# A change to a kernel

A Trainium2 kernel in raw Bass. Each change is traced through the code before it is run; then its result is given, and at the end why.

## The inputs

From the reference program:

~~~python
D_MODEL = 1024
BATCH = 1
SEQ = 1024
DEPTH = 1
DEC_BATCH = 8
DEC_SEQ = 4
PAST_LEN = 8192
PAGE_SIZE = 128
MLA_HEADS = 8
Q_RANK = 384
KV_RANK = 256
NOPE_DIM = 64
ROPE_DIM = 32
V_DIM = 64
ROPE_THETA = 10000.0
SOFTMAX_SCALE = (NOPE_DIM + ROPE_DIM) ** -0.5
Q_BLOCK = 128
RWKV_HEADS = 8
RWKV_HEAD = 64
RWKV_DIM = RWKV_HEADS * RWKV_HEAD
W_LORA = 64
A_LORA = 64
G_LORA = 128
SHIFT_DIM = 3 * RWKV_DIM + W_LORA + A_LORA + G_LORA
GN_EPS = 64e-5
IN_DIM = Q_RANK + KV_RANK + ROPE_DIM + SHIFT_DIM + 2 * D_MODEL
IN_SPLITS = (Q_RANK, Q_RANK + KV_RANK, Q_RANK + KV_RANK + ROPE_DIM, Q_RANK + KV_RANK + ROPE_DIM + SHIFT_DIM)
RWKV_SPLITS = (RWKV_DIM, 2 * RWKV_DIM, 3 * RWKV_DIM, 3 * RWKV_DIM + W_LORA, 3 * RWKV_DIM + W_LORA + A_LORA)
FFN_DIM = 2816
PLE_DIM = 256
NORM_EPS = 1e-6
kernel_name = "mla_rwkv7_gated_macaron_decode_step"
~~~

The reference program's inputs, by name, type and shape:

~~~text
x_prompt: float32 [1, 1024, 1024]
x_sample: float32 [8, 4, 1024]
p_prompt: float32 [1, 1, 1024, 256]
p_sample: float32 [1, 8, 4, 256]
cache_ckv: float32 [1, 640, 128, 256]
cache_kpe: float32 [1, 640, 128, 32]
state_wkv: float32 [1, 8, 8, 64, 64]
state_shift: float32 [1, 8, 1792]
page_table: int32 [8, 64]
ffn1_pre_g: float32 [1, 1024]
ffn1_wg: float32 [1, 1024, 2816]
ffn1_wu: float32 [1, 1024, 2816]
ffn1_wd: float32 [1, 2816, 1024]
ffn1_post_g: float32 [1, 1024]
mix_pre_g: float32 [1, 1024]
w_in: float32 [1, 1024, 4512]
q_norm_g: float32 [1, 384]
w_uq: float32 [1, 384, 768]
kv_norm_g: float32 [1, 256]
w_uk: float32 [1, 256, 8, 64]
w_uv: float32 [1, 256, 8, 64]
w_oa: float32 [1, 512, 1024]
rwkv_mu: float32 [1, 1792]
rwkv_w0: float32 [1, 512]
rwkv_w_up: float32 [1, 64, 512]
rwkv_a0: float32 [1, 512]
rwkv_a_up: float32 [1, 64, 512]
rwkv_g_up: float32 [1, 128, 512]
rwkv_k_k: float32 [1, 512]
rwkv_k_a: float32 [1, 512]
rwkv_r_k: float32 [1, 8, 64]
rwkv_ln_w: float32 [1, 512]
rwkv_ln_b: float32 [1, 512]
w_ob: float32 [1, 512, 1024]
w_out: float32 [1, 1024, 1024]
mix_post_g: float32 [1, 1024]
ffn2_pre_g: float32 [1, 1024]
ffn2_wg: float32 [1, 1024, 2816]
ffn2_wu: float32 [1, 1024, 2816]
ffn2_wd: float32 [1, 2816, 1024]
ffn2_post_g: float32 [1, 1024]
ple_pre_g: float32 [1, 1024]
w_ple_gate: float32 [1, 1024, 1024]
w_ple_proj: float32 [1, 256, 1024]
ple_post_g: float32 [1, 1024]
~~~

## The kernel

This version passes the check below. Parts that the changes do not touch are left out, as marked.

~~~python
from contextlib import ExitStack
import numpy as np
import concourse.bass as bass
from concourse import mybir
F32 = mybir.dt.float32
F32R = mybir.dt.float32r
I32 = mybir.dt.int32
ALU = mybir.AluOpType
ACT = mybir.ActivationFunctionType
AX = mybir.AxisListType
P = 128
D_MODEL, SEQ, DEC_BATCH, DEC_SEQ = 1024, 1024, 8, 4
T_DEC = DEC_BATCH * DEC_SEQ
T = SEQ + T_DEC
NTB, TB = 3, T // 3
NTILE = 9
KC = D_MODEL // P
FFN_DIM = 2816
NF = FFN_DIM // P
MLA_HEADS, Q_RANK, KV_RANK, NOPE, ROPE, V_DIM = 8, 384, 256, 64, 32, 64
QK = NOPE + ROPE
SOFTMAX_SCALE = QK ** -0.5
PAGE, N_PAGES = 128, 64
LAT = KV_RANK + ROPE
RWKV_DIM = 512
NPAIR = RWKV_DIM // P
CHUNK = 32
GN_EPS, NORM_EPS = 64e-5, 1e-6
N_RW, N_GATE = 14, 16
U_RW, U_GATE, U_CQ, U_CKV, U_KPE = 0, 14, 30, 33, 35
N_IN = 36
# ... lines 32 to 35 left out
    def enter_context(self, cm):
        got = super().enter_context(cm)
        if isinstance(got, bass.SemaphoreHandle):
            self.used.append(got.num)
        return got
# ... lines 41 to 56 left out
def wait(eng, sem, value):
    if isinstance(value, int) and value <= 0:
        return
    eng.wait_ge(sem, value)
# ... lines 61 to 66 left out
        self.env, self.chunks, self.dim = env, chunks, dim
        def sb(n, shape):
            return ctx.enter_context(nc.sbuf_tensor(f"{name}_{n}", shape, F32))
        def sem(n):
            return ctx.enter_context(nc.semaphore(f"{name}_{n}"))
# ... lines 72 to 137 left out
def ffn_phase(nc, env, name, x, g_col, wgu, wd):
    NS = NF // 2
    LOOP_FROM, LOOP_TO = 3, NS - 1
    with Phase(nc) as ctx:
        def sb(n, shape, dt=F32):
            return ctx.enter_context(nc.sbuf_tensor(f"{name}_{n}", shape, dt))
        def sem(n):
            return ctx.enter_context(nc.semaphore(f"{name}_{n}"))
# ... lines 146 to 198 left out
        def _(sp):
            def step(s, sv):
                for u in units(s):
                    wait(sp, lo_done, nth(s, u) - (1 if u == 0 and sv > 0 else 2 if sv == NS else 3))
                    src = wgu[bass.ds(s * 4 + u, 1)] if u < 4 else wd[bass.ds(s * 2 + (u - 6), 1)]
# ... lines 204 to 365 left out
    def __init__(self, nc, ctx, name, src, cols, per=1):
        self.per = per
        def sb(n, dt):
            return ctx.enter_context(nc.sbuf_tensor(f"{name}_{n}", [P, 2, cols], dt))
        def sem(n):
            return ctx.enter_context(nc.semaphore(f"{name}_{n}"))
        self.src = src
# ... lines 373 to 399 left out
def input_projection_phase(nc, env, x, g_col, w_units, proj):
    with Phase(nc) as ctx:
        def sb(n, shape, dt=F32):
            return ctx.enter_context(nc.sbuf_tensor(f"in_{n}", shape, dt))
        def sem(n):
            return ctx.enter_context(nc.semaphore(f"in_{n}"))
# ... lines 406 to 413 left out
        unit_out = sem("unit_out")
# ... lines 415 to 483 left out
def residual_phase(nc, env, name, x, g_col, coef, res, h_out):
    with Phase(nc) as ctx:
        def sem(n):
            return ctx.enter_context(nc.semaphore(f"{name}_{n}"))
        old = ctx.enter_context(nc.sbuf_tensor(f"{name}_old", [P, KC, T], F32))
# ... lines 489 to 533 left out
def merge_phase(nc, env, x, oa_dram, yb_dram, proj, w_units):
    HC, NI = KC // 2, KC // 2
    with Phase(nc) as ctx:
        def sb(n, shape, dt=F32):
            return ctx.enter_context(nc.sbuf_tensor(f"mg_{n}", shape, dt))
        def sem(n):
            return ctx.enter_context(nc.semaphore(f"mg_{n}"))
        src, gates = x, x[:, 0:4, :].rearrange("p (k a) t -> p k a t", k=2)
# ... lines 542 to 642 left out
def embedding_phase(nc, env, x, g_col, w_units, pemb):
    PC, NI = 2, KC // 2
    with Phase(nc) as ctx:
        def sb(n, shape, dt=F32):
            return ctx.enter_context(nc.sbuf_tensor(f"pl_{n}", shape, dt))
        def sem(n):
            return ctx.enter_context(nc.semaphore(f"pl_{n}"))
# ... lines 650 to 706 left out
        def _(pe):
            pe.wait_ge(u_lo_ready, KC)
            pe.wait_ge(p_lo_ready, 1)
            for n in range(KC):
                wu.ready(pe, n // 2, n % 2)
                for b in range(NTB):
# ... lines 713 to 715 left out
                    wu.product(pe, ps[:, m % 2, 0, 0:TB], n % 2, 0, KC, u_hi, u_lo, t)
                    wu.product(pe, ps[:, m % 2, 1, 0:TB], n % 2, KC, PC, p_hi, p_lo, t)\
                        .then_inc(wu.used, 1)
# ... lines 719 to 725 stand in the diff
    with Phase(nc) as ctx:
        def sb(n, shape, dt=F32):
            return ctx.enter_context(nc.sbuf_tensor(f"ma_{n}", shape, dt))
        def sem(n):
            return ctx.enter_context(nc.semaphore(f"ma_{n}"))
        cq, ckv, kpe = sb("cq", [P, QC, T]), sb("ckv", [P, RC, T]), sb("kpe", [P, T])
        uq, uk, uv = sb("uq", [P, QC, H * QK]), sb("uk", [P, RC, H * NOPE]), sb("uv", [P, RC, H * V_DIM])
        uk_t = sb("uk_t", [NOPE, H, KV_RANK])
        cs = sb("cs", [QK, 2, T])
        rot_w = sb("rot_w", [QK, ROPE])
        turn = sb("turn", [QK, T])
# ... lines 737 to 740 left out
        psb = ctx.enter_context(nc.psum_tensor("ma_psb", [P, NTB, 512], F32))
# ... lines 742 to 745 left out
        q_done, q_out, rot_done, turned, cosed, roped = (sem(n) for n in
# ... lines 747 to 756 left out
        def _(sp):
            sp.dma_start(cq[:, :, :], proj[U_CQ:U_CQ + QC].rearrange("c p t -> p c t")).then_inc(act_in, 16)
            sp.dma_start(ckv[:, :, :], proj[U_CKV:U_CKV + RC].rearrange("c p t -> p c t")).then_inc(act_in, 16)
            sp.dma_start(kpe[:, :], proj[U_KPE]).then_inc(act_in, 16)
            for dst, src in ((uq[:, :, :], w_uq), (uk[:, :, :], w_uk), (uv[:, :, :], w_uv),
                             (uk_t[:, :, :], w_uk_t), (cs[:, :, :], rope[0]), (rot_w[:, :], rope[1])):
                sp.dma_start(dst, src).then_inc(w_in, 16)
# ... lines 764 to 774 left out
        def _(act):
# ... lines 776 to 782 left out
            for h in range(H):
                act.wait_ge(q_done, h + 1)
                act.activation(chunks3(q_t[:, h, :]), psa[0:QK, :, 0:TB], ACT.Copy).then_inc(q_out, 1)
            for h in range(H):
                act.wait_ge(k_done, h + 1)
                act.activation(k_t[0:NOPE, h, :].rearrange("p (a t) -> p a t", a=2), psa[0:NOPE, 0:2, :],
                               ACT.Copy).then_inc(k_out, 1)
        @block.vector
        def _(dve):
# ... lines 792 to 801 left out
            dve.wait_ge(nk.sq_ready, RC)
# ... lines 803 to 806 left out
            for n in range(NR):
# ... lines 808 to 810 left out
                dve.tensor_tensor(chunks3(turn[NOPE:QK, :]), psb[NOPE:QK, :, 0:TB],
                                  chunks3(cs[NOPE:QK, 1, :]), ALU.mult).then_inc(turned, 1)
                dve.tensor_tensor(x, x, cs[NOPE:QK, 0, :], ALU.mult).then_inc(cosed, 1)
                dve.wait_ge(cosed, n + 1)
                dve.wait_ge(turned, n + 1)
                dve.tensor_tensor(x, x, turn[NOPE:QK, :], ALU.add).then_inc(roped, 1)
            dve.wait_ge(rows_done, 1)
# ... lines 818 to 831 stand in the diff
                dve.wait_ge(v_done, t + 1)
                dve.tensor_copy(v[:, t, :], psn[:, t % 2, :]).then_inc(v_out, 1)
        @block.gpsimd
        def _(pool):
            pool.wait_ge(roped, NR)
            for h in range(H):
                pool.tensor_copy(k_t[NOPE:QK, h, :], kpe[NOPE:QK, 0:SEQ]).then_inc(kpe_spread, 1)
        @block.tensor
        def _(pe):
# ... lines 841 to 847 left out
            def rotate(n):
                src = q_t[:, n, :] if n < H else kpe[0:QK, :]
                if n < H:
                    pe.wait_ge(q_out, n + 1)
                wait(pe, turned, n)
# ... lines 853 to 867 left out
            pe.wait_ge(ckv_scaled, RC)
            pe.wait_ge(q_out, H)
# ... lines 870 to 877 left out
            for c in range(RC):
                pe.transpose(psn[0:T_DEC, 0, c * P:(c + 1) * P], ckv[:, c, SEQ:], env.ident[:, :])
            pe.wait_ge(roped, NR)
# ... lines 881 to 890 stand in the diff
            for t in range(SEQ // P):
                wait(pe, v_out, t - 1)
                for c in range(RC):
                    mm = pe.matmul(psn[:, t % 2, :], ckv[:, c, t * P:(t + 1) * P], uv[:, c, :],
                                   start=(c == 0), stop=(c == RC - 1))
                mm.then_inc(v_done, 1)
def prompt_attention_phase(nc, env, q_t, k_t, v, mask, oa_dram):
    H, NB = MLA_HEADS, SEQ // P
    with Phase(nc) as ctx:
        def sb(n, shape, dt=F32):
            return ctx.enter_context(nc.sbuf_tensor(f"pa_{n}", shape, dt))
        def sem(n):
            return ctx.enter_context(nc.semaphore(f"pa_{n}"))
        diag_mask = sb("mask", [P, P])
# ... lines 905 to 909 left out
        ps_s = ctx.enter_context(nc.psum_tensor("pa_s", [P, 2, SEQ], F32))
        ps_t = ctx.enter_context(nc.psum_tensor("pa_t", [P, 2, 512], F32))
        ps_o = ctx.enter_context(nc.psum_tensor("pa_o", [P, 512], F32))
# ... lines 913 to 915 left out
        exped, t_done, t_out = sem("exped"), sem("t_done"), sem("t_out")
        pv_done, inv_done, o_out, ot_done, ot_out = (sem(n) for n in
# ... lines 918 to 934 left out
        def _(pe):
# ... lines 936 to 956 left out
            def weighted(n):
# ... lines 958 to 965 left out
            def turn_out(qb):
# ... lines 967 to 1016 left out
        def _(act):
            def exponent(n):
# ... lines 1019 to 1023 left out
                act.activation(prob[:, k, 0:(qb + 1) * P], ps_s[:, k, 0:(qb + 1) * P], ACT.Exp,
                               bias=nmax[:, k:k + 1], scale=SOFTMAX_SCALE,
                               accum_out=rsum[:, qb, h:h + 1]).then_inc(exped, 1)
            def copy_out(qb):
                act.wait_ge(ot_done, qb + 1)
                wait(act, stored[qb % 2], 16 * (qb // 2))
                act.activation(o_t[:, qb % 2, :, :], ps_ot[:, :].rearrange("p (c t) -> p c t", c=4),
                               ACT.Copy).then_inc(ot_out, 1)
            exponent(0)
            for n, (qb, h) in enumerate(items):
                if n + 1 < len(items):
                    exponent(n + 1)
                for m in range(first_group[n], last_group[n] + 1):
                    _, g, w = groups[m]
                    act.wait_ge(t_done, m + 1)
                    wait(act, pv_done, n - 1)
                    act.activation(prob_t[:, n % 2, g * 512:g * 512 + w * P], ps_t[:, m % 2, 0:w * P],
                                   ACT.Copy).then_inc(t_out, 1)
# ... lines 1042 to 1052 stand in the diff
        def sem(n):
# ... lines 1054 to 1077 stand in the diff
            ("shifted", "exped", "sum1", "sum_all", "inv_done"))
# ... lines 1079 to 1085 stand in the diff
            body(2, 0, 1)
            with eng.Fori(1, NB // 2 - 1) as i:
                body(i * 2 + 1, 1, i * 2)
# ... lines 1089 to 1111 stand in the diff
            sp.wait_ge(head_out, 1)
            sp.dma_start(oa_dram[:, :, SEQ:], o_t[:, :, :]).then_inc(stored, 16)
# ... lines 1114 to 1147 stand in the diff
                              mask[:, :].rearrange("p (a n) -> p a n", a=1).broadcast_to([DEC_SEQ, NB, NQ]),
# ... lines 1149 to 1188 stand in the diff
                            .then_inc(sum1, 1)
                if b is not None:
                    scores_out(b, k, NG - 1)
# ... lines 1192 to 1200 stand in the diff
                        inv[:, :].rearrange("p (a n) -> p a n", a=1).broadcast_to([P, RC, NQ]),
                        ALU.mult).then_inc(o_out, 1)
            phases(dve, body)
            dve.wait_ge(head_done, 1)
            for half in range(2):
                r = slice(half * V_DIM, (half + 1) * V_DIM)
                ins = dve.tensor_copy(o_t[r, :, :], ps_s[r, half, 0:4 * T_DEC].rearrange("p (c t) -> p c t", c=4))
# ... lines 1208 to 1273 stand in the diff
                r = slice((h % 2) * V_DIM, (h % 2 + 1) * V_DIM)
                o = (h // 2) * T_DEC
                for c in range(RC):
                    mm = pe.matmul(ps_s[r, h % 2, o:o + T_DEC], uv[:, c, h * V_DIM:(h + 1) * V_DIM],
# ... lines 1278 to 1284 left out
def shift_mix(nc, dve, padded, diff, out, mu, sems, n):
# ... lines 1286 to 1294 left out
    dve.scalar_tensor_tensor(out=out[:, 0:SEQ], in0=diff[:, 0:SEQ], scalar=mu, in1=cur_p,
                             op0=ALU.mult, op1=ALU.add).then_inc(sems[1], 1)
    dve.scalar_tensor_tensor(out=o_s, in0=d_s, scalar=mu, in1=cur_s,
                             op0=ALU.mult, op1=ALU.add).then_inc(sems[1], 1)
def load_padded(sp, padded, proj, unit, shift, sem):
    tail = padded[:, SEQ + 1:].rearrange("p (b t) -> p b t", t=DEC_SEQ + 1)
    sp.dma_start(padded[:, 1:SEQ + 1], proj[U_RW + unit, :, 0:SEQ]).then_inc(sem, 16)
# ... lines 1302 to 1305 left out
def lora_phase(nc, env, lw, lg, proj, shift, mu_lora, new_shift):
    with Phase(nc) as ctx:
        def sem(n):
            return ctx.enter_context(nc.semaphore(f"lo_{n}"))
# ... lines 1310 to 1313 left out
        zeroed, loaded, diffed, mixed = sem("zeroed"), sem("loaded"), sem("diffed"), sem("mixed")
# ... lines 1315 to 1342 left out
        def sb(n, shape):
            return ctx.enter_context(nc.sbuf_tensor(f"rw_{n}", shape, F32))
# ... lines 1345 to 1350 left out
def prepare_pair_phase(nc, env, pr, p, proj, shift, params, par, lora_w, lw, lg, not_start):
    with Phase(nc) as ctx:
        def sb(n, shape=(P, T)):
            return ctx.enter_context(nc.sbuf_tensor(f"pp{p}_{n}", list(shape), F32))
        def sem(n):
            return ctx.enter_context(nc.semaphore(f"pp{p}_{n}"))
# ... lines 1357 to 1360 left out
        kk, kk2, inv = sb("kk"), sb("kk2"), sb("inv")
# ... lines 1362 to 1365 left out
        loaded, w_in, zeroed = sem("loaded"), sem("w_in"), sem("zeroed")
        diffed, mixed = sem("diffed"), sem("mixed")
        w_done, a_done, g_done, n_done = sem("w_done"), sem("a_done"), sem("g_done"), sem("n_done")
        sg_done, a_out, g_out, sq_done, n_floor, n_log, inv_done = (sem(n) for n in
# ... lines 1370 to 1483 left out
def delta_rule_phase(nc, env, pr, p, masks, state_in, wkv_prompt, wkv_sample):
    LEVELS = 4
    with Phase(nc) as ctx:
        def sb(n, shape):
            return ctx.enter_context(nc.sbuf_tensor(f"dr{p}_{n}", shape, F32))
        def sem(n):
            return ctx.enter_context(nc.semaphore(f"dr{p}_{n}"))
        GT = 3
# ... lines 1492 to 1498 left out
        trans, add = sb("trans", [P, GT, 8, P]), sb("add", [P, GT, 8, P])
# ... lines 1500 to 1524 left out
        by = {"turn": by_act, "seed": by_act, "nv": by_act, "gh": by_act}
# ... lines 1526 to 1576 left out
        def _(act):
            for n, (kind, t, a) in enumerate(jobs):
# ... lines 1579 to 1582 left out
                if kind == "turn":
# ... lines 1584 to 1586 left out
                    dst, src = tok[:, own(t), :, :], bank.rearrange("p (a n) -> p a n", a=4)
                elif kind == "seed":
                    dst, src = xx[:, own(t), 0:2, :], bank[:, 0:256].rearrange("p (a n) -> p a n", a=2)
                elif kind == "nv":
                    dst, src = nv[:, own(t), :], bank[:, 0:P]
                else:
                    dst, src = gh[:, own(t), :, :], bank[:, 0:256].rearrange("p (a n) -> p a n", a=2)
# ... lines 1594 to 1765 left out
def finish_pair_phase(nc, env, pr, p, par, yb_dram):
    with Phase(nc) as ctx:
        def sb(n):
            return ctx.enter_context(nc.sbuf_tensor(f"fp{p}_{n}", [P, T], F32))
        def sem(n):
            return ctx.enter_context(nc.semaphore(f"fp{p}_{n}"))
        sq, inv, bonus = sb("sq"), sb("inv"), sb("bonus")
# ... lines 1773 to 1801 left out
        def _(dve):
# ... lines 1803 to 1809 left out
            dve.tensor_tensor(pr.y[:, :], pr.y[:, :], inv[:, :], ALU.mult).then_inc(scaled, 1)
            dve.wait_ge(scaled, 1)
            dve.tensor_scalar(pr.y[:, :], pr.y[:, :], par[:, PAR_LNW:PAR_LNW + 1], par[:, PAR_LNB:PAR_LNB + 1],
                              ALU.mult, ALU.add).then_inc(affine, 1)
            dve.wait_ge(affine, 1)
            dve.wait_ge(bonus_done, 1)
            dve.tensor_tensor(pr.y[:, :], pr.y[:, :], bonus[:, :], ALU.add).then_inc(summed, 1)
# ... lines 1817 to 1823 left out
def load_constants(nc, copies):
    with Phase(nc) as ctx:
        constants_in = ctx.enter_context(nc.semaphore("constants_in"))
        block = ctx.enter_context(nc.Block())
        @block.sync
        def _(sp):
            for dst, src in copies:
                sp.dma_start(dst, src).then_inc(constants_in, 16)
# ... lines 1832 to 1836 left out
def build(nc, a, o):
    def scratch(name, shape):
        return nc.dram_tensor(name, shape, F32, kind="Internal").ap()
    proj = scratch("proj", [N_IN, P, T])
    h1, h2, h3 = (scratch(n, [P, KC, T]) for n in ("h1", "h2", "h3"))
    oa_dram, yb_dram = scratch("oa", [P, 4, T]), scratch("yb", [P, NPAIR, T])
    new_rows, new_cols = scratch("new_rows", [T_DEC, LAT]), scratch("new_cols", [LAT, T_DEC])
    with ExitStack() as kept:
        def sb(n, shape, ctx=kept):
            return ctx.enter_context(nc.sbuf_tensor("c_" + n, shape, F32))
        env = Env()
        env.ident, env.ones, env.block_ones = sb("ident", [P, P]), sb("ones", [P, P]), sb("block_ones", [P, P])
        env.eps, env.gn_eps = sb("eps", [P, 1]), sb("gn_eps", [P, 1])
        gains = sb("gains", [P, len(GAINS), KC])
        g_q, g_kv = sb("g_q", [P, 3]), sb("g_kv", [P, 2])
        g = {n: gains[:, i, :] for i, n in enumerate(GAINS)}
        with ExitStack() as ctx:
            x = sb("x1", [P, KC, T], ctx)
            load_constants(nc, [(env.ident[:, :], a["ident"]), (env.ones[:, :], a["ones"]),
                                (env.block_ones[:, :], a["block_ones"]), (env.eps[:, :], a["eps"]),
                                (env.gn_eps[:, :], a["gn_eps"]), (gains[:, :, :], a["gains"]),
                                (g_q[:, :], a["g_q"]), (g_kv[:, :], a["g_kv"]), (x[:, :, :], a["x"])])
            ffn_phase(nc, env, "f1", x, g["ffn1_pre_g"], a["ffn1_gu"], a["ffn1_d"])
# ... lines 1860 to 1876 stand in the diff
            seed, pair = sb("seed", [P, P], ctx), sb("pair", [P, P], ctx)
            in_chunk = sb("in_chunk", [P, P // CHUNK + DEC_BATCH], ctx)
            load_constants(nc, [(strict[:, :, :, :], a["strict"]), (level[:, :, :], a["level"]),
                                (seed[:, :], a["seed"]), (pair[:, :], a["block_ones"]),
# ... lines 1881 to 1904 left out
def _constants():
    i = np.arange(P)
    ident = np.eye(P)
    same_head = (i[:, None] // 64 == i[None, :] // 64)
    inv = (np.float32(10000.0) ** (-np.arange(0, ROPE, 2, dtype=np.float32) / np.float32(ROPE))).astype(np.float32)
# ... lines 1910 to 1912 left out
    cos_sin[NOPE:, 0], cos_sin[NOPE:, 1] = np.tile(np.cos(ang), (2, 1)), np.tile(np.sin(ang), (2, 1))
# ... lines 1914 to 1920 left out
    new_mask = np.where(np.arange(DEC_SEQ)[:, None] <= t4[None, :], 0.0, -1e30)
# ... lines 1922 to 1929 left out
        level[:, n] = ((i[:, None] // (2 * s) == i[None, :] // (2 * s)) & (i[:, None] // s % 2 == 1)
                       & (i[None, :] // s % 2 == 0))
    seed = (i[None, :] == i[:, None] + 1) & (i[:, None] % 2 == 0)
# ... lines 1933 to 1939 stand in the diff
    return {k: v.astype(np.float32) for k, v in out.items()}
def _lay_out(w):
    w = {k: np.asarray(v) for k, v in w.items()}
    one = {k: v[0] for k, v in w.items() if k not in ("x_prompt", "x_sample", "page_table")}
# ... lines 1944 to 1989 left out
    return tuple(np.ascontiguousarray(v) for v in out)
# ... lines 1991 to 2001 left out
~~~

## The check

Each version is built for the chip and then run in the instruction-level simulator with its race detector on. The run must end, and the outputs must be finite and agree with the reference within bounds. A version can fail by a data race, a semaphore race, a deadlock, NaN or inf, wrong values, a read of memory that it has not written, or a refusal by the build. The simulator fills memory that was never written with NaN and refuses most reads of bytes that still belong to an earlier tile. The race detector takes semaphore waits and drains, with what follows from them, as order. Queue order serves between TensorE's matmuls and transposes, except in the row-tile case below; on another engine it does not order a compute instruction's write after an earlier compute instruction's read, whatever the distance. It also counts as data races, when nothing orders them, two engines on one PSUM bank and 32-partition quadrant, reads included; two matmuls from different row tiles of one tiling mode into one bank and quadrant; and two Pool instructions in which different Q7 cores both read or both write the same 16 partitions, the cores being counted from each operand's start partition. A wait on an engine's compute instruction covers its earlier compute instructions. Most reads of SBUF or PSUM bytes last written under another tensor's name are refused, padding included.

## Change 1, to the kernel above

~~~diff
--- before.py
+++ after.py
@@ -719,7 +719,7 @@
                     if m == 0:
                         norm.pe_sums(pe, psn[:, 1, :])
                         norm.pe_spread(pe, nbanks)
-def mla_projection_phase(nc, env, q_t, k_t, v, q_cat, g_q, g_kv, proj, w_uq, w_uk, w_uk_t, w_uv,
+def mla_projection_phase(nc, env, q_t, k_t, v, q_lat, q_pe, g_q, g_kv, proj, w_uq, w_uk, w_uk_t, w_uv,
                          rope, ckv_out, kpe_out, new_rows, new_cols):
     QC, RC = Q_RANK // P, KV_RANK // P
     H = MLA_HEADS
@@ -818,14 +818,11 @@
             dve.tensor_copy(rows[:, 0:KV_RANK], psn[0:T_DEC, 0, 0:KV_RANK])
             dve.tensor_copy(rows[:, KV_RANK:], psn[0:T_DEC, 0, KV_RANK + NOPE:KV_RANK + QK]).then_inc(rows_out, 1)
             dve.wait_ge(lat_done, 1)
-            for c in range(3):
-                m = QK if c < 2 else NOPE
-                dve.tensor_copy(
-                    q_cat[0:m, c].rearrange("p b (h t) -> p h b t", h=H),
-                    (psb[0:m, c // 2, (c % 2) * 256:(c % 2) * 256 + 256])
-                    .rearrange("p (h b t) -> p h b t", h=H, b=DEC_BATCH))
+            for c in range(RC):
+                dve.tensor_copy(q_lat[:, c].rearrange("p b (h t) -> p h b t", h=H),
+                                psb[:, 0, c * 256:(c + 1) * 256].rearrange("p (h b t) -> p h b t", h=H, b=DEC_BATCH))
             dve.wait_ge(roped, NR)
-            dve.tensor_copy(q_cat[NOPE:QK, 2].rearrange("p b (h t) -> p h b t", h=H),
+            dve.tensor_copy(q_pe[NOPE:QK].rearrange("p b (h t) -> p h b t", h=H),
                             q_t[NOPE:QK, :, SEQ:].rearrange("p h (b t) -> p h b t", b=DEC_BATCH))\
                 .then_inc(lat_out, 1)
             for t in range(SEQ // P):
@@ -881,10 +878,9 @@
             pe.transpose(psn[0:T_DEC, 0, KV_RANK:KV_RANK + QK], kpe[0:QK, SEQ:], env.ident[0:QK, 0:QK])\
                 .then_inc(rows_done, 1)
             for h in range(H):
-                for c in range(3):
-                    m = QK if c < 2 else NOPE
-                    o = (c % 2) * 256 + h * T_DEC
-                    mm = pe.matmul(psb[0:m, c // 2, o:o + T_DEC], uk_t[:, h, c * QK:c * QK + m],
+                for c in range(RC):
+                    o = c * 256 + h * T_DEC
+                    mm = pe.matmul(psb[:, 0, o:o + T_DEC], uk_t[:, h, c * P:(c + 1) * P],
                                    q_t[0:NOPE, h, SEQ:], start=True, stop=True)
             mm.then_inc(lat_done, 1)
             pe.wait_ge(rows_out, 1)
@@ -1042,11 +1038,17 @@
                 if h == 4 and qb > 0:
                     copy_out(qb - 1)
             copy_out(NB - 1)
-def sample_attention_phase(nc, env, q_cat, cache, page_table, new_rows, new_cols, new_mask, w_uv, oa_dram):
+def sample_attention_phase(nc, env, q_lat, q_pe, cache, page_table, row_number, new_rows, new_cols, new_mask, w_uv,
+                           oa_dram):
     H, NB, NQ = MLA_HEADS, DEC_BATCH, MLA_HEADS * DEC_SEQ
     NPG, GRP = N_PAGES + 1, 16
     NG = N_PAGES // GRP
     RC = KV_RANK // P
+    QUAD = P // ROPE
+    NQD = N_PAGES // QUAD
+    BY_SP = 7
+    PV_FROM = 6
+    PV_UPTO = [max(0, min(NQD, -(-(t - PV_FROM + 1) * NQD // (NQD - PV_FROM)))) for t in range(NQD + 1)]
     with Phase(nc) as ctx:
         def sb(n, shape, dt=F32):
             return ctx.enter_context(nc.sbuf_tensor(f"sa_{n}", shape, dt))
@@ -1054,24 +1056,34 @@
             return ctx.enter_context(nc.semaphore(f"sa_{n}"))
         def psum(n, shape):
             return ctx.enter_context(nc.psum_tensor(f"sa_{n}", shape, F32))
-        table = sb("table", [1, NB * N_PAGES], I32)
+        table, row_no = sb("table", [P, NB * N_PAGES], I32), sb("row_no", [P, 1])
+        rows_at = sb("rows_at", [P, NB * N_PAGES], I32)
+        rows_now = sb("rows_now", [P, 2, N_PAGES], I32)
+        holder = sb("holder", [1, 2, NG])
         pages = sb("pages", [P, 2, NPG, LAT])
-        mask, own_t, own_s = sb("mask", [DEC_SEQ, NQ]), sb("own_t", [QK, 3, NB, DEC_SEQ]), sb("own_s", [P, NB, NQ])
-        turned = sb("turned", [QK, 4, 3 * P])
-        q = sb("q", [QK, 2, 3, NQ])
+        mask, own_s = sb("mask", [DEC_SEQ, NQ]), sb("own_s", [P, NB, NQ])
+        own_t, own_pe = sb("own_t", [P, RC, NB, DEC_SEQ]), sb("own_pe", [ROPE, NB, DEC_SEQ])
+        turned = sb("turned", [P, 2, 2 * RC + 1, QUAD // 2 * P])
+        rotary = sb("rotary", [P, 2, P])
+        q_block = sb("q_block", [P, NB, QUAD, NQ])
+        q = sb("q", [P, 2, RC + QUAD, NQ])
         st = sb("st", [P, 2, NPG, NQ])
         row_max, top, top_diag = sb("row_max", [P, NQ]), sb("top", [NQ, 1]), sb("top_diag", [NQ, NQ])
         top_all, row_sum, inv = sb("top_all", [P, NQ]), sb("row_sum", [P, NQ]), sb("inv", [P, NQ])
         o_lat = sb("o_lat", [P, RC, NB, NQ])
         uv, o_t = sb("uv", [P, RC, H * V_DIM]), sb("o_t", [P, 4, T_DEC])
-        ps_t, ps_s = psum("ps_t", [P, 4, 512]), psum("ps_s", [P, 2, 512])
+        ps_t, ps_s = psum("ps_t", [P, 2, 2, 512]), psum("ps_s", [P, 2, 512])
         ps_o, ps_m = psum("ps_o", [P, 512]), psum("ps_m", [P, 512])
-        consts_in, zeroed = sem("consts_in"), sem("zeroed")
+        ps_p = ps_m[:, 256:]
+        consts_in, zeroed, blocked = sem("consts_in"), sem("zeroed"), sem("blocked")
+        rows_at_ready, rows_now_ready = sem("rows_at_ready"), sem("rows_now_ready")
         own_done, own_out = sem("own_done"), sem("own_out")
-        page_in = [[sem(f"page_in{k}{g}") for g in range(NG)] for k in range(2)]
+        sp_pages = [[sem(f"sp_pages{k}{g}") for g in range(NG)] for k in range(2)]
+        pool_pages = [[sem(f"pool_pages{k}{g}") for g in range(NG)] for k in range(2)]
         row_in = [sem("row_in0"), sem("row_in1")]
-        q_ready, turn_done, page_scored, s_out = sem("q_ready"), sem("turn_done"), sem("page_scored"), sem("s_out")
-        turn_out = [sem("turn_out_even"), sem("turn_out_odd")]
+        q_ready, turn_done, quad_scored, s_out = sem("q_ready"), sem("turn_done"), sem("quad_scored"), sem("s_out")
+        packed = sem("packed")
+        act_turned, dve_turned = sem("act_turned"), sem("dve_turned")
         max1, max1_t, max2, max_diag, max_all, max_out = (sem(n) for n in
             ("max1", "max1_t", "max2", "max_diag", "max_all", "max_out"))
         shifted, exped, sum1, sum_all, inv_done = (sem(n) for n in
@@ -1079,7 +1091,7 @@
         weighted, o_out = sem("weighted"), sem("o_out")
         head_done, head_out, stored = sem("head_done"), sem("head_out"), sem("stored")
         block = ctx.enter_context(nc.Block())
-        PAGES_SEM = GRP * 16
+        N_CONSTS = 6
         def phases(eng, body):
             body(0, 0, None)
             body(1, 1, 0)
@@ -1089,23 +1101,34 @@
                 body(i * 2 + 2, 0, i * 2 + 1)
             body(NB - 1, 1, NB - 2)
             body(None, 0, NB - 1)
+        def pages_free(eng, b, g):
+            wait(eng, weighted, b * NG + (g + 1 - 2 * NG))
+        def group_landed(eng, b, k, g):
+            for by, n in ((sp_pages, BY_SP), (pool_pages, GRP - BY_SP)):
+                if isinstance(b, int):
+                    eng.wait_ge(by[k][g], (b // 2 + 1) * n * 16)
+                else:
+                    eng.wait_ge(by[k][g], (b - k) * (n * 8) + n * 16)
         @block.sync
         def _(sp):
-            for dst, src in ((table[:, :], page_table), (mask[:, :], new_mask), (uv[:, :, :], w_uv),
-                             (own_t[:, :, :, :], new_cols)):
+            for dst, src in ((table[:, :], page_table.broadcast_to([P, NB * N_PAGES])), (row_no[:, :], row_number),
+                             (mask[:, :], new_mask), (uv[:, :, :], w_uv),
+                             (own_t[:, :, :, :], new_cols[0:RC * P].rearrange("(c p) (b t) -> p c b t", c=RC, b=NB)),
+                             (own_pe[:, :, :], new_cols[RC * P:LAT].rearrange("p (b t) -> p b t", b=NB))):
                 sp.dma_start(dst, src).then_inc(consts_in, 16)
-            sp.wait_ge(consts_in, 64)
-            sp.wait_ge(zeroed, 2)
+            sp.wait_ge(zeroed, 4)
+            for n in range(QUAD):
+                sp.dma_start(q_block[n * ROPE:(n + 1) * ROPE, :, n, :], q_pe[NOPE:QK, :, :]).then_inc(blocked, 16)
+            sp.wait_ge(consts_in, 16 * N_CONSTS)
             def sequence(b, k):
                 for g in range(NG):
-                    with sp.Fori(0, GRP) as j:
-                        page = sp.value_load(table[0:1, bass.ds(b * N_PAGES + j + g * GRP, 1)],
-                                             min_val=0, max_val=cache.shape[0] - 1)
-                        wait(sp, weighted, b - 1)
-                        sp.dma_start(pages[:, k, bass.ds(j + g * GRP, 1), :].rearrange("p a n -> p (a n)"),
-                                     cache[bass.ds(page, 1)].rearrange("a p n -> p (a n)"))\
-                            .then_inc(page_in[k][g], 16)
-                wait(sp, weighted, b - 1)
+                    mine = range((g + 1) * GRP - BY_SP, (g + 1) * GRP)
+                    numbers = [sp.value_load(table[0:1, bass.ds(b * N_PAGES + j, 1)], min_val=0,
+                                             max_val=cache.shape[0] - 1) for j in mine]
+                    pages_free(sp, b, g)
+                    for j, number in zip(mine, numbers):
+                        sp.dma_start(pages[:, k, j, :], cache[bass.ds(number, 1)].rearrange("a p n -> p (a n)"))\
+                            .then_inc(sp_pages[k][g], 16)
                 sp.dma_start(pages[0:DEC_SEQ, k, N_PAGES, :],
                              new_rows[bass.ds(b, 1)].rearrange("a t n -> t (a n)")).then_inc(row_in[k], 16)
             pairs(sp, 0, NB // 2, lambda i, k: sequence(i * 2 + k, k))
@@ -1114,34 +1137,67 @@
             sp.wait_ge(stored, 16)
         @block.gpsimd
         def _(pool):
+            pool.memset(q_block[:, :, :, :], 0.0).then_inc(zeroed, 1)
             for k in range(2):
                 pool.memset(pages[:, k, N_PAGES, :], 0.0).then_inc(zeroed, 1)
             pool.memset(own_s[:, :, :], -1e30).then_inc(zeroed, 1)
+            pool.wait_ge(rows_at_ready, 1)
+            pool.wait_ge(blocked, 16 * QUAD)
+            cache_rows = cache.rearrange("a p n -> (a p) n")
             def sequence(i, k):
                 b = i * 2 + k
-                wait(pool, page_scored, (b - 1) * N_PAGES)
-                pool.tensor_copy(q[:, k, :, :], q_cat[:, :, bass.ds(b, 1), :].rearrange("p c a n -> p c (a n)"))\
+                wait(pool, quad_scored, (b - 1) * NQD)
+                rows_b = rows_at[:, bass.ds(b * N_PAGES, N_PAGES)]
+                pool.tensor_copy(rows_now[:, k, :], rows_b).then_inc(rows_now_ready, 1)
+                pool.wait_ge(rows_now_ready, b + 1)
+                pool.tensor_copy(q[:, k, 0:RC, :], q_lat[:, :, bass.ds(b, 1), :].rearrange("p c a n -> p c (a n)"))\
                     .then_inc(q_ready, 1)
+                pool.tensor_copy(q[:, k, RC:, :], q_block[:, bass.ds(b, 1), :, :].rearrange("p a j n -> p (a j) n"))\
+                    .then_inc(q_ready, 1)
+                for g in range(NG):
+                    pages_free(pool, b, g)
+                    pool.tensor_tensor(holder[:, k, g:g + 1], env.ones[0:1, 0:1], env.ones[0:1, 0:1], ALU.mult)
+                    for j in range(g * GRP, (g + 1) * GRP - BY_SP):
+                        pool.indirect_dma_start(
+                            pages[:, k, j, :], None, cache_rows,
+                            bass.IndirectOffsetOnAxis(ap=rows_now[:, k, j:j + 1], axis=0))\
+                            .then_inc(pool_pages[k][g], 16)
             pairs(pool, 0, NB // 2, sequence)
-        def copy_turned(copy, eng, b, j):
-            eng.wait_ge(turn_done, b * N_PAGES + (j + 1))
-            wait(eng, page_scored, b * N_PAGES + (j - 3))
-            copy(turned[:, j % 4, :], ps_t[0:QK, j % 4, 0:3 * P]).then_inc(turn_out[j % 2], 1)
         @block.scalar
         def _(act):
+            def pack(b, k, t):
+                n = b * NQD + t
+                if t % (GRP // QUAD) == 0:
+                    group_landed(act, b, k, t // (GRP // QUAD))
+                wait(act, turn_done, n * 2 - 2)
+                act.activation(rotary[:, t % 2, :].rearrange("p (j n) -> p j n", j=QUAD),
+                               pages[:, k, t * QUAD:(t + 1) * QUAD, RC * P:LAT], ACT.Copy).then_inc(packed, 1)
             def body(b, k, old):
-                for j in range(0, N_PAGES, 2):
+                if b is not None:
+                    pack(b, k, 0)
+                for t in range(NQD):
                     if b is not None:
-                        copy_turned(lambda o, i: act.activation(o, i, ACT.Copy), act, b, j)
-                    if old is not None and j == 36:
+                        n = b * NQD + t
+                        act.wait_ge(turn_done, n * 2 + 1)
+                        wait(act, quad_scored, n - 1)
+                        act.activation(turned[:, t % 2, 0:2, :], ps_t[:, t % 2, 0, :].rearrange("p (c n) -> p c n", c=2),
+                                       ACT.Copy).then_inc(act_turned, 1)
+                        act.wait_ge(turn_done, n * 2 + 2)
+                        act.activation(turned[:, t % 2, 2 * RC, 0:P], ps_p[:, (t % 2) * P:(t % 2 + 1) * P],
+                                       ACT.Copy).then_inc(act_turned, 1)
+                        if t + 1 < NQD:
+                            pack(b, k, t + 1)
+                    if old is not None and t == 3:
                         act.wait_ge(shifted, old + 1)
                         act.activation(st[:, 1 - k, :, :], st[:, 1 - k, :, :], ACT.Exp,
                                        scale=SOFTMAX_SCALE).then_inc(exped, 1)
             phases(act, body)
         @block.vector
         def _(dve):
-            dve.wait_ge(consts_in, 64)
-            dve.wait_ge(zeroed, 3)
+            dve.wait_ge(consts_in, 16 * N_CONSTS)
+            dve.tensor_scalar(rows_at[:, :], table[:, :], float(PAGE), row_no[:, 0:1], ALU.mult, ALU.add)\
+                .then_inc(rows_at_ready, 1)
+            dve.wait_ge(zeroed, 4)
             dve.wait_ge(own_done, 1)
             dve.tensor_tensor(own_s[0:DEC_SEQ, :, :],
                               ps_m[0:DEC_SEQ, 0:NB * NQ].rearrange("p (b n) -> p b n", b=NB),
@@ -1149,40 +1205,44 @@
                               ALU.add).then_inc(own_out, 1)
             dve.wait_ge(own_out, 1)
             def scores_out(b, k, g):
-                dve.wait_ge(page_scored, b * N_PAGES + (g + 1) * GRP)
+                dve.wait_ge(quad_scored, b * NQD + (g + 1) * (GRP // QUAD))
                 if g == 0:
-                    wait(dve, weighted, b - 1)
+                    wait(dve, weighted, (b - 1) * NG)
                     dve.tensor_copy(st[:, k, N_PAGES, :],
                                     own_s[:, bass.ds(b, 1), :].rearrange("p a n -> p (a n)")).then_inc(s_out, 1)
                 dve.tensor_copy(st[:, k, g * GRP:(g + 1) * GRP, :],
                                 ps_s[:, g % 2, :].rearrange("p (j n) -> p j n", j=GRP)).then_inc(s_out, 1)
             def body(b, k, old):
-                for j in range(1, N_PAGES, 2):
+                for t in range(NQD):
                     if b is not None:
-                        copy_turned(dve.tensor_copy, dve, b, j)
-                        if j % GRP == 5 and j > GRP:
-                            scores_out(b, k, j // GRP - 1)
+                        n = b * NQD + t
+                        dve.wait_ge(turn_done, n * 2 + 2)
+                        wait(dve, quad_scored, n - 1)
+                        dve.tensor_copy(turned[:, t % 2, 2:4, :], ps_t[:, t % 2, 1, :].rearrange("p (c n) -> p c n", c=2))\
+                            .then_inc(dve_turned, 1)
+                        if t % 4 == 1 and t > 4:
+                            scores_out(b, k, t // 4 - 1)
                     if old is None:
                         continue
                     s = st[:, 1 - k, :, :]
-                    if j == 3:
+                    if t == 0:
                         dve.wait_ge(s_out, (old + 1) * (NG + 1))
                         wait(dve, max1_t, old)
                         dve.tensor_reduce(row_max[:, :], s.rearrange("p j n -> p n j"), AX.X, ALU.max)\
                             .then_inc(max1, 1)
-                    if j == 11:
+                    if t == 1:
                         dve.wait_ge(max1_t, old + 1)
                         dve.tensor_reduce(top[:, :], ps_m[0:NQ, 0:P], AX.X, ALU.max).then_inc(max2, 1)
                         dve.wait_ge(max2, old + 1)
                         dve.tensor_scalar(top_diag[:, :], env.ident[0:NQ, 0:NQ], top[:, 0:1], None,
                                           ALU.mult).then_inc(max_diag, 1)
-                    if j == 23:
+                    if t == 2:
                         dve.wait_ge(max_all, old + 1)
                         dve.tensor_copy(top_all[:, :], ps_m[:, 128:128 + NQ]).then_inc(max_out, 1)
                         dve.wait_ge(max_out, old + 1)
                         dve.tensor_tensor(s, s, top_all[:, :].rearrange("p (a n) -> p a n", a=1)
                                           .broadcast_to([P, NPG, NQ]), ALU.subtract).then_inc(shifted, 1)
-                    if j == 45:
+                    if t == 7:
                         dve.wait_ge(exped, old + 1)
                         wait(dve, sum_all, old)
                         dve.tensor_reduce(row_sum[:, :], s.rearrange("p j n -> p n j"), AX.X, ALU.add)\
@@ -1192,9 +1252,9 @@
                 if old is not None:
                     dve.wait_ge(sum_all, old + 1)
                     wait(dve, o_out, old)
-                    dve.reciprocal(inv[:, :], ps_m[:, 256:256 + NQ]).then_inc(inv_done, 1)
+                    dve.reciprocal(inv[:, :], ps_m[:, 160:160 + NQ]).then_inc(inv_done, 1)
                     dve.wait_ge(inv_done, old + 1)
-                    dve.wait_ge(weighted, old + 1)
+                    dve.wait_ge(weighted, (old + 1) * NG)
                     dve.tensor_tensor(
                         o_lat[:, :, bass.ds(old, 1), :].rearrange("p c a n -> p c (a n)"),
                         ps_o[:, 0:RC * NQ].rearrange("p (c n) -> p c n", c=RC),
@@ -1208,66 +1268,86 @@
             ins.then_inc(head_out, 1)
         @block.tensor
         def _(pe):
-            pe.wait_ge(consts_in, 64)
+            pe.wait_ge(consts_in, 16 * N_CONSTS)
+            pe.wait_ge(blocked, 16 * QUAD)
             for b in range(NB):
-                for c in range(3):
-                    mm = pe.matmul(ps_m[0:DEC_SEQ, b * NQ:(b + 1) * NQ], own_t[:, c, b, :], q_cat[:, c, b, :],
-                                   start=(c == 0), stop=(c == 2))
+                o = ps_m[0:DEC_SEQ, b * NQ:(b + 1) * NQ]
+                for c in range(RC):
+                    pe.matmul(o, own_t[:, c, b, :], q_lat[:, c, b, :], start=(c == 0), stop=False)
+                mm = pe.matmul(o, own_pe[:, b, :], q_block[0:ROPE, b, 0, :], start=False, stop=True)
             mm.then_inc(own_done, 1)
             pe.wait_ge(own_out, 1)
-            def turn(b, k, j):
-                if j % GRP == 0:
-                    pe.wait_ge(page_in[k][j // GRP], page_count(b, k))
-                wait(pe, turn_out[j % 2], b * (N_PAGES // 2) + (j // 2 - 1))
-                for c in range(3):
-                    mm = pe.transpose(ps_t[0:QK, j % 4, c * P:(c + 1) * P], pages[:, k, j, c * QK:(c + 1) * QK],
-                                      env.ident[:, :])
-                mm.then_inc(turn_done, 1)
-            def page_count(b, k):
-                if isinstance(b, int):
-                    return (b // 2 + 1) * PAGES_SEM
-                return (b - k) * (PAGES_SEM // 2) + PAGES_SEM
-            def score(b, k, j):
-                if j == 0:
-                    pe.wait_ge(q_ready, b + 1)
-                if j % GRP == 0:
-                    g = j // GRP
+            def row_count(b, k):
+                return (b // 2 + 1) * 16 if isinstance(b, int) else (b - k) * 8 + 16
+            def turn(b, k, t):
+                n = b * NQD + t
+                if t % (GRP // QUAD) == 0:
+                    group_landed(pe, b, k, t // (GRP // QUAD))
+                wait(pe, act_turned, n * 2 - 2)
+                wait(pe, dve_turned, n - 1)
+                for half in range(2):
+                    for m in range(4):
+                        j, c = t * QUAD + half * 2 + m // 2, m % 2
+                        mm = pe.transpose(ps_t[:, t % 2, half, m * P:(m + 1) * P], pages[:, k, j, c * P:(c + 1) * P],
+                                          env.ident[:, :])
+                    if half == 1:
+                        pe.wait_ge(packed, n + 1)
+                        mm = pe.transpose(ps_p[:, (t % 2) * P:(t % 2 + 1) * P],
+                                          rotary[:, t % 2, :], env.ident[:, :])
+                    mm.then_inc(turn_done, 1)
+            def score(b, k, t):
+                n = b * NQD + t
+                g = t // (GRP // QUAD)
+                if t == 0:
+                    pe.wait_ge(q_ready, b * 2 + 2)
+                if t % (GRP // QUAD) == 0:
                     wait(pe, s_out, b * (NG + 1) + (g - 1 + (g >= 2)))
-                pe.wait_ge(turn_out[j % 2], b * (N_PAGES // 2) + (j // 2 + 1))
-                o = (j % GRP) * NQ
-                for c in range(3):
-                    mm = pe.matmul(ps_s[:, (j // GRP) % 2, o:o + NQ], turned[:, j % 4, c * P:(c + 1) * P],
-                                   q[:, k, c, :], start=(c == 0), stop=(c == 2))
-                mm.then_inc(page_scored, 1)
+                pe.wait_ge(act_turned, n * 2 + 2)
+                pe.wait_ge(dve_turned, n + 1)
+                o = (t % (GRP // QUAD)) * QUAD * NQ
+                pe.matmul(ps_s[:, g % 2, o:o + QUAD * NQ], turned[:, t % 2, 2 * RC, 0:P],
+                          q[:, k, RC:, :], start=True, stop=False)
+                for j in range(QUAD):
+                    for c in range(RC):
+                        mm = pe.matmul(ps_s[:, g % 2, o + j * NQ:o + (j + 1) * NQ],
+                                       turned[:, t % 2, j, c * P:(c + 1) * P], q[:, k, c, :],
+                                       start=False, stop=(j == QUAD - 1 and c == RC - 1))
+                mm.then_inc(quad_scored, 1)
+            def weigh(k, t):
+                js = [*range(t * QUAD, (t + 1) * QUAD)] + ([N_PAGES] if t == NQD - 1 else [])
+                for j in js:
+                    for c in range(RC):
+                        mm = pe.matmul(ps_o[:, c * NQ:(c + 1) * NQ], pages[:, k, j, c * P:(c + 1) * P],
+                                       st[:, k, j, :], start=(j == 0 and c == 0),
+                                       stop=(j == N_PAGES and c == RC - 1))
+                if t % (GRP // QUAD) == GRP // QUAD - 1:
+                    mm.then_inc(weighted, 1)
             def body(b, k, old):
-                for j in range(N_PAGES + 2):
-                    if b is not None and j < N_PAGES:
-                        turn(b, k, j)
-                    if b is not None and j >= 2:
-                        score(b, k, j - 2)
+                for t in range(NQD + 1):
+                    if b is not None and t < NQD:
+                        turn(b, k, t)
+                    if b is not None and t > 0:
+                        score(b, k, t - 1)
                     if old is None:
                         continue
-                    if j == 8:
+                    if t == 1:
                         pe.wait_ge(max1, old + 1)
                         wait(pe, o_out, old)
                         pe.transpose(ps_m[0:NQ, 0:P], row_max[:, :], env.ident[:, :]).then_inc(max1_t, 1)
-                    if j == 17:
+                    if t == 2:
                         pe.wait_ge(max_diag, old + 1)
                         pe.matmul(ps_m[:, 128:128 + NQ], env.ones[0:NQ, :], top_diag[:, :], start=True, stop=True)\
                             .then_inc(max_all, 1)
-                    if j == 56:
+                    if t == PV_FROM:
+                        pe.wait_ge(exped, old + 1)
+                        pe.wait_ge(row_in[1 - k], row_count(old, 1 - k))
+                    if t >= PV_FROM:
+                        for n in range(PV_UPTO[t - 1], PV_UPTO[t]):
+                            weigh(1 - k, n)
+                    if t == 10:
                         pe.wait_ge(sum1, old + 1)
-                        pe.matmul(ps_m[:, 256:256 + NQ], env.ones[:, :], row_sum[:, :], start=True, stop=True)\
+                        pe.matmul(ps_m[:, 160:160 + NQ], env.ones[:, :], row_sum[:, :], start=True, stop=True)\
                             .then_inc(sum_all, 1)
-                if old is not None:
-                    pe.wait_ge(row_in[1 - k], row_count(old, 1 - k))
-                    for c in range(RC):
-                        for j in range(NPG):
-                            mm = pe.matmul(ps_o[:, c * NQ:(c + 1) * NQ], pages[:, 1 - k, j, c * P:(c + 1) * P],
-                                           st[:, 1 - k, j, :], start=(j == 0), stop=(j == NPG - 1))
-                    mm.then_inc(weighted, 1)
-            def row_count(b, k):
-                return (b // 2 + 1) * 16 if isinstance(b, int) else (b - k) * 8 + 16
             phases(pe, body)
             pe.wait_ge(o_out, NB)
             for h in range(H):
@@ -1860,17 +1940,16 @@
             residual_phase(nc, env, "r1", x, g["ffn1_post_g"], 0.5, a["x"], h1)
             input_projection_phase(nc, env, x, g["mix_pre_g"], a["w_in_units"], proj)
         with ExitStack() as outer:
-            q_cat = sb("q_cat", [QK, 3, DEC_BATCH, MLA_HEADS * DEC_SEQ], outer)
+            q_lat = sb("q_lat", [P, KV_RANK // P, DEC_BATCH, MLA_HEADS * DEC_SEQ], outer)
+            q_pe = sb("q_pe", [QK, DEC_BATCH, MLA_HEADS * DEC_SEQ], outer)
             with ExitStack() as ctx:
                 q_t, k_t = sb("q_t", [QK, MLA_HEADS, T], ctx), sb("k_t", [QK, MLA_HEADS, SEQ], ctx)
                 v = sb("v", [P, SEQ // P, MLA_HEADS * V_DIM], ctx)
-                mla_projection_phase(nc, env, q_t, k_t, v, q_cat, g_q, g_kv, proj, a["uq"], a["uk"], a["uk_t"],
+                mla_projection_phase(nc, env, q_t, k_t, v, q_lat, q_pe, g_q, g_kv, proj, a["uq"], a["uk"], a["uk_t"],
                                      a["uv"], (a["cos_sin"], a["rot"]), o["ckv"], o["kpe"], new_rows, new_cols)
                 prompt_attention_phase(nc, env, q_t, k_t, v, a["causal"], oa_dram)
-            sample_attention_phase(nc, env, q_cat, a["cache"], a["table"],
-                                   new_rows.rearrange("(b t) n -> b t n", b=DEC_BATCH),
-                                   new_cols.rearrange("(c p) (b t) -> p c b t", c=3, b=DEC_BATCH),
-                                   a["new_mask"], a["uv"], oa_dram)
+            sample_attention_phase(nc, env, q_lat, q_pe, a["cache"], a["table"], a["row_number"],
+                                   new_rows.rearrange("(b t) n -> b t n", b=DEC_BATCH), new_cols, a["new_mask"], a["uv"], oa_dram)
         with ExitStack() as ctx:
             lw, lg, par = sb("lw", [P, T], ctx), sb("lg", [P, T], ctx), sb("par", [P, N_PAR], ctx)
             strict, level = sb("strict", [P, 2, 4, P], ctx), sb("level", [P, 4, P], ctx)
@@ -1933,7 +2012,7 @@
     in_chunk = np.concatenate([i[:, None] // CHUNK == np.arange(P // CHUNK)[None, :],
                                i[:, None] // DEC_SEQ == np.arange(DEC_BATCH)[None, :]], 1)
     start = np.concatenate([np.arange(SEQ) % CHUNK != 0, np.arange(T_DEC) % DEC_SEQ != 0])
-    out = dict(ident=ident, ones=np.ones((P, P)), block_ones=same_head, eps=np.full((P, 1), NORM_EPS),
+    out = dict(ident=ident, row_number=i[:, None], ones=np.ones((P, P)), block_ones=same_head, eps=np.full((P, 1), NORM_EPS),
                gn_eps=np.full((P, 1), GN_EPS), cos_sin=cos_sin, rot=rot, causal=causal, new_mask=new_mask,
                strict=strict, level=level, seed=seed, in_chunk=in_chunk,
                not_start=np.broadcast_to(start[None, :], (P, T)))
~~~

### Trace

1. The diff, in order.
- Projection: `q_cat` becomes `q_lat` [P,2,8,32] and `q_pe` [QK,8,32]. Latent matmuls go to `psb` bank 0 and copies come from it.
- Sample setup: new `row_no`, `rows_at`, `rows_now`, `holder`, `rotary`, `q_block`; reshaped `turned`, `q`, `ps_t`; `ps_p = ps_m[:, 256:]`; new semaphores.
- SP: six constant DMAs, four `q_block` fills, seven page loads per group of 16.
- Pool: memsets, `rows_now`, two `q` copies, nine indirect loads per group.
- ACT: `pack`, two of the three turned copies of each tile, the exponent at t=3.
- DVE: `rows_at`, the third of those copies, softmax steps at t=0, 1, 2, 7; the sum moves to column 160.
- PE: quads of four pages, rotary through `ps_p`, weighing spread over t=6..16.
- `build` and `_constants`: renamed buffers and `row_number`.

2. Projection. For c=0,1 and h=0..7, o runs 0..480 in steps of 32, so bank 0 holds 512 columns. Every matmul has `start=True` and stands alone, so clearing the bank's bits loses no sum. DVE waits `lat_done`, and the `q_pe` rows 64:96 are written after `roped`. The consumer reads `q_pe[NOPE:QK]`, exactly those rows. `q_lat` is filled on all 128 partitions.

3. Does space fit? Per partition: `pages` 149,760, `st` 16,640, `turned` 10,240, `q_block` 4,096, `uv` 4,096, the two tables 4,096, `o_lat` 2,048, `q` 1,536, `rotary` 1,024, `own_s` 1,024, the rest about 2,500; the outer q buffers add 3,072 and the constants about 1,800. That is near 202,000 bytes, against about 208 KiB. PSUM: `ps_t` 4 banks, `ps_s` 2, `ps_o` 1, `ps_m` 1, eight in all. Both fit.

4. First writers. `q_block` is zeroed by Pool; SP waits `zeroed` at 4 before filling, and PE and Pool wait `blocked` at 64. `rows_now` is written by Pool and waited at b+1 before the indirect loads. Rewriting it for b+2 waits `quad_scored` (b+1)*16, which needs every page of b to have landed. `rotary` is packed before its transpose, which waits `packed` n+1. No unwritten read appears.

5. Accumulation. Each quad's rotary matmul has `start=True` over 128 columns: it clears the bank's bits and sets its own. The eight latent matmuls with `start=False` then add. The next quad's clear touches bits only, and earlier columns are finished. In `weigh`, only j=0,c=0 starts; c=1 finds clear bits and overwrites. The sums hold.

6. Page reuse. `pages_free` for b=2,g=0 waits `weighted` ≥ 8+1-8=1, the first weighed group of b=0. PE increments once per four quads, four times per sequence. For b=2,g=3 it waits 4, also covering page 64, whose row DMA follows on SP. The landed counts are 112 and 144 for the first use, all that group can have received. No early pass.

7. Two tiles of `ps_p`: may PE's turn(t+1) write its half while ACT still reads tile t in the same bank? The `act_turned` wait alone reaches only tile t-1. But the transpose also waits `packed` n+2, and `pack(t+1)` stands after ACT's `ps_p` read of tile t. A wait on an engine's compute instruction covers its earlier compute instructions, so that pair is ordered.

8. The same bank also carries the softmax columns: `ps_m` is [P,512] F32, one 2 KiB bank, and `ps_p` is its upper half. The Trainium skill's PSUM page says two engines on one bank and quadrant collide even at disjoint columns, reads against reads included. The own-score use at the start is closed by PE's `pe.wait_ge(own_out, 1)`, and body(0,0,None) has no softmax.

9. Now body(1,1,0), b=1, t=1, n=17. PE's turn writes `ps_p` and raises `turn_done` to 36. ACT then reads `ps_p[:, 128:256]`. Next on PE come score(0), waiting `act_turned` 34 and `dve_turned` 17 (tile 16 only), then `pe.wait_ge(max1, 1)` and the transpose into `ps_m[0:NQ, 0:P]`. `max1` comes from DVE at t=0. Does any of these cover ACT's read of tile 17? That read raises `act_turned` to 36, and PE has waited only for 34. Nothing orders PE's write against ACT's read in quadrant 0.

10. Continuing: DVE at t=1 waits `max1_t` 1 and reads `ps_m[0:NQ, 0:P]`. PE goes to turn(2), n=18, waiting `act_turned` 34, `dve_turned` 17 and `packed` 19. DVE's copy for n=16 at t=0 gives 17, ahead of the `top` reduction. `packed` 19 comes from ACT, whose waits are `turn_done` and `quad_scored` 16, none on `max2`. So the rotary transpose of tile 18 writes the bank while DVE may be reading it. PE's `max_diag` wait stands only after turn(2) and score(1). A second unordered pair.

11. Further on, DVE's `top_all` copy from columns 128:160 at t=2 and ACT's `ps_p` read of tile 18 follow different semaphores, and both are reads by different engines on one bank. PE's turn(3) does not wait `max_out` either. The pattern recurs in every body with both b and old set.

12. Could something stop the run before this? Page waits in body 0 and 1 depend only on loads into free slots, so no cycle forms. Operands are legal as printed: Pool never touches PSUM, and transposes are fp32 within one bank. The forecast is therefore a data race on the `ps_m` bank, first in the second body, where ACT's `ps_p` read and PE's row-max transpose meet, with the DVE `top` read against turn(2) next. It rests on missing order, not on a particular schedule.

Verdict before the run: it fails with a data race (chance of passing: 6 in 100).

### Result

The version failed with a data race.

~~~text
PsumBankConflict: PSUM bank conflict (core 0): PE WRITE(sa_ps_m) and the earlier Activation READ(sa_ps_m) both use PSUM bank 7, partitions 0-31, and nothing orders them: the earlier instruction is Activation instruction #449 and engine PE is only synchronized with Activation instructions through #447.
Prior Instruction I-9796 : ACT Activation wait:S[sa_turn_done]>=36 out=[dt.float32@sa_turned_set+2304:[[2560, 128], [1, 128]]] in=[dt.float32@sa_ps_m_set+384:[[512, 128], [1, 128]], 0, 1, 0] func=ActivationFunctionType.Copy  update:S[sa_act_turned]++1
Current Instruction I-11905 :  PE Matmult wait:S[sa_max1]>=1 out=[dt.float32@sa_ps_m_set:[[512, 32], [1, 128]]] in=[dt.float32@c_ident_set:[[128, 128], [1, 128]], dt.float32@sa_row_max_set:[[32, 128], [1, 32]]] start_tensor_calc=True stop_tensor_calc=True is_transpose=True tile_size=(128, 32) tile_position=(0, 0)  update:S[sa_max1_t]++1
~~~

## Trying a fix

Step 9 found it: `sa_max1`>=1 leaves Activation #449, waiting `sa_turn_done`>=36, unordered; PE is synchronized through #447. Step 10 names another pair. Softmax results need a bank ACT never reads: `ps_o`, already guarded by `o_out`. The sum's clear must follow weighing there.

~~~diff
--- before.py
+++ after.py
@@ -1233,5 +1233,5 @@
                     if t == 1:
                         dve.wait_ge(max1_t, old + 1)
-                        dve.tensor_reduce(top[:, :], ps_m[0:NQ, 0:P], AX.X, ALU.max).then_inc(max2, 1)
+                        dve.tensor_reduce(top[:, :], ps_o[0:NQ, 0:P], AX.X, ALU.max).then_inc(max2, 1)
                         dve.wait_ge(max2, old + 1)
                         dve.tensor_scalar(top_diag[:, :], env.ident[0:NQ, 0:NQ], top[:, 0:1], None,
@@ -1239,5 +1239,5 @@
                     if t == 2:
                         dve.wait_ge(max_all, old + 1)
-                        dve.tensor_copy(top_all[:, :], ps_m[:, 128:128 + NQ]).then_inc(max_out, 1)
+                        dve.tensor_copy(top_all[:, :], ps_o[:, 128:128 + NQ]).then_inc(max_out, 1)
                         dve.wait_ge(max_out, old + 1)
                         dve.tensor_tensor(s, s, top_all[:, :].rearrange("p (a n) -> p a n", a=1)
@@ -1253,5 +1253,5 @@
                     dve.wait_ge(sum_all, old + 1)
                     wait(dve, o_out, old)
-                    dve.reciprocal(inv[:, :], ps_m[:, 160:160 + NQ]).then_inc(inv_done, 1)
+                    dve.reciprocal(inv[:, :], ps_o[:, 160:160 + NQ]).then_inc(inv_done, 1)
                     dve.wait_ge(inv_done, old + 1)
                     dve.wait_ge(weighted, (old + 1) * NG)
@@ -1334,8 +1334,8 @@
                         pe.wait_ge(max1, old + 1)
                         wait(pe, o_out, old)
-                        pe.transpose(ps_m[0:NQ, 0:P], row_max[:, :], env.ident[:, :]).then_inc(max1_t, 1)
+                        pe.transpose(ps_o[0:NQ, 0:P], row_max[:, :], env.ident[:, :]).then_inc(max1_t, 1)
                     if t == 2:
                         pe.wait_ge(max_diag, old + 1)
-                        pe.matmul(ps_m[:, 128:128 + NQ], env.ones[0:NQ, :], top_diag[:, :], start=True, stop=True)\
+                        pe.matmul(ps_o[:, 128:128 + NQ], env.ones[0:NQ, :], top_diag[:, :], start=True, stop=True)\
                             .then_inc(max_all, 1)
                     if t == PV_FROM:
@@ -1345,7 +1345,7 @@
                         for n in range(PV_UPTO[t - 1], PV_UPTO[t]):
                             weigh(1 - k, n)
-                    if t == 10:
+                    if t == NQD:
                         pe.wait_ge(sum1, old + 1)
-                        pe.matmul(ps_m[:, 160:160 + NQ], env.ones[:, :], row_sum[:, :], start=True, stop=True)\
+                        pe.matmul(ps_o[:, 160:160 + NQ], env.ones[:, :], row_sum[:, :], start=True, stop=True)\
                             .then_inc(sum_all, 1)
             phases(pe, body)
~~~

After the own scores, only PE and ACT use `ps_m`, ordered by `packed`. In `ps_o`, `max_diag`, then `max_out` through `exped`, close the maximum steps; `PV_UPTO[15]` is 16, so the sum at t=16 follows all weighing, and `sum_all` precedes both DVE reads. `o_out` guards the next transpose. No space is added. The remaining risk is a fault in later bodies that the race hid. Chance of passing: 85 in 100.

The patched version stopped with an error in the simulator.

~~~text
RuntimeError: Attempt to update semaphore #234 dr2_done but it's being used by a software dma
~~~

### A second try, on top of the first

The run got past the bank conflict and reached a delta-rule phase, so the first fault is gone and another shows. Update of semaphore #234, named `dr2_done`, is refused because a software DMA uses that number. The only printed software DMAs are Pool's `indirect_dma_start` calls, which change 1 added; they increment `pool_pages`. Those eight semaphores belong to the sample phase's context, so their numbers are freed at its end, and the later phase for pair 2 likely received one of them for ordinary increments. `Phase` records numbers in `used`, likely to clear them, but clearing does not end that ownership. A repair can keep the eight numbers from later allocation: `kept` holds them to the kernel's end, while `ctx.used` still lists them. Changing only `dr2_done` would leave seven numbers exposed.

~~~diff
--- before.py
+++ after.py
@@ -1080,5 +1080,6 @@
         own_done, own_out = sem("own_done"), sem("own_out")
         sp_pages = [[sem(f"sp_pages{k}{g}") for g in range(NG)] for k in range(2)]
-        pool_pages = [[sem(f"pool_pages{k}{g}") for g in range(NG)] for k in range(2)]
+        pool_pages = env.pool_pages
+        ctx.used.extend(s.num for row in pool_pages for s in row)
         row_in = [sem("row_in0"), sem("row_in1")]
         q_ready, turn_done, quad_scored, s_out = sem("q_ready"), sem("turn_done"), sem("quad_scored"), sem("s_out")
@@ -1949,4 +1950,6 @@
                                      a["uv"], (a["cos_sin"], a["rot"]), o["ckv"], o["kpe"], new_rows, new_cols)
                 prompt_attention_phase(nc, env, q_t, k_t, v, a["causal"], oa_dram)
+            env.pool_pages = [[kept.enter_context(nc.semaphore(f"sa_pool_pages{k}{g}")) for g in range(4)]
+                              for k in range(2)]
             sample_attention_phase(nc, env, q_lat, q_pe, a["cache"], a["table"], a["row_number"],
                                    new_rows.rearrange("(b t) n -> b t n", b=DEC_BATCH), new_cols, a["new_mask"], a["uv"], oa_dram)
~~~

No later phase can receive the eight numbers while `kept` is open, so ordinary instructions no longer update a semaphore that the indirect loads used. The counts and waits inside the sample phase stay the same. Eight fewer semaphores remain for later phases, and the handling of `used` on exit is left out. Wrong values in the new attention could still show at the final comparison, since the run never reached it. Chance of passing: 80 in 100.

The patched version passed the check.

The run confirms the two patches together; the patched version was not run on a chip. The bank patch cures the race and gives up the sum's place at t=10 amid weighing, now t=16. "need a bank ACT never reads" is too strong: added waits on `ps_m` could serve. In `ps_o` the sum could also stay at t=10 with `start=False` and `stop=False`, after the first weighing matmul, but only if DVE's last `weighted` wait also stood before the `reciprocal`, which would otherwise read the bank while PE may still be weighing. That #234 was a freed `pool_pages` number is a guess at left-out lines, and `ctx.used.extend` was not tested alone.

## Why change 1 failed

The deciding rule, in the check and in the Trainium skill's PSUM page, is bank and 32-partition quadrant, not address; disjoint columns do not help. Before change 1, only PE and DVE used `ps_m`: it carried no page transposes, ACT never read it, and PE and DVE handed it over by `own_out`, `max1_t`, `max_diag` and the waits that follow.

A chip would be harmed when the two accesses overlap: the page reports PSUM_COLLISION, status 1004 and wrong read data. How often they overlap here is not run.

The second fault has another rule: the simulator refuses an ordinary instruction's update of a semaphore number that a software DMA uses. The Trainium skill's DMA page likewise asks for a dedicated semaphore, at 0 on its first DMA use. Before the change no printed line issued a software DMA, so reuse of a number by a later phase met no such refusal. What a chip does with such a reused number is not shown.

The trace in hindsight. Step 9 decided the first fault. Its counts for `act_turned`, 34 against 36, come from the code; the 36 in the message is `turn_done`.

Step 1 has one slip: "weighing spread over t=6..16". `PV_UPTO[15]` is ceil(10·16/10) = 16, so t=16 weighs nothing and the range is t=6..15. No later step rests on it, and the patch does not need t=16 to be free: the `weigh` loop stands before the sum in that turn of the loop.

The first result settles step 9. It does not test the other pairs of steps 10 and 11, which the code supports: turn(2) waits 34, 17 and 19, none after the `top` read. The patched version has none of them, since its softmax columns lie in `ps_o`, which ACT never reads. Step 12's claim that no cycle forms was asserted, not worked through; the passing run reached the end with the same page waits.

The trace lists Pool's indirect loads and the new semaphores but does not ask who uses those semaphore numbers after the phase. That fault showed only once the race was gone.

To carry over. When a change places a new buffer in spare columns of an existing PSUM bank, check every pair of engines on that whole bank and quadrant for a wait covering the last access, not only the waits for the new columns. When it adds software DMAs, check also that no ordinary instruction, in a later phase too, increments their semaphore numbers while the software DMA's ownership lasts, which clearing does not end.
